# A change to a kernel

A Trainium2 kernel in raw Bass. Each change is traced through the code before it is run; then its result is given, and at the end why.

## The inputs

From the reference program:

~~~python
D_MODEL = 1024
BATCH = 1
SEQ = 1024
DEPTH = 1
GLA_HEADS = 4
GLA_DK = 64
GLA_DV = 128
GLA_RANK = 16
GLA_GATE_TEMP = 16.0
GLA_CHUNK = 64
GLA_WIDTH = GLA_HEADS * GLA_DV
DIFF_HEADS = 4
DIFF_DH = 64
DIFF_DV = 2 * DIFF_DH
DIFF_WIDTH = DIFF_HEADS * DIFF_DV
Q_BLOCK = 128
MIX_WIDTH = GLA_WIDTH + DIFF_WIDTH
REL_BUCKETS = 32
REL_MAX_DIST = 128
D_FF = 2816
CONV_WIDTH = 3
N_MOD = 6
EPS = 1e-6
IN_SIZES = (
    GLA_HEADS * GLA_DK,
    GLA_HEADS * GLA_DK,
    GLA_WIDTH,
    GLA_WIDTH,
    GLA_RANK,
    GLA_RANK,
    DIFF_HEADS * 2 * DIFF_DH,
    DIFF_HEADS * 2 * DIFF_DH,
    DIFF_WIDTH,
)
IN_TOTAL = sum(IN_SIZES)
_first_inputs = first_inputs
_narrow_inputs = first_inputs
DEPTH_2 = 2
GRID_W = 64
CTX_LEN = 256
MIX_WIDTH_2 = D_MODEL
S5_WIDTH = (3 * MIX_WIDTH_2) // 4
FNET_WIDTH = MIX_WIDTH_2 - S5_WIDTH
S5_H = 16
S5_GROUPS = S5_WIDTH // S5_H
S5_P = 64
FNET_GROUPS = 4
FNET_GW = FNET_WIDTH // FNET_GROUPS
POOL_WIDTH = MIX_WIDTH_2 // 2
CONV_K = 3
def setup_inputs(seed=0):
    out = dict(first_inputs(seed))
    for name, value in second_inputs(seed + 1).items():
        if name != "x":
            out[name + "_2"] = value
    return out
def setup_inputs(seed=0):
    import zlib
    import numpy as np
    out = dict(_drawn_inputs(seed))
    spreads = {}
    factors = {'diff_lambda_q1': 30.656,
     'diff_lambda_q2': 8.0,
     'ctx_2': 64.0,
     'c_ctx_2': 64.0,
     'norm_g_2': 8.0,
     'ada_b_2': 3.869,
     's5_lam_re_2': 64.0,
     's5_lam_im_2': 37.728,
     's5_log_step_2': 58.92,
     's5_b_re_2': 49.072,
     's5_b_im_2': 43.24,
     's5_c_re_2': 53.624,
     's5_c_im_2': 50.536,
     's5_d_2': 7.824,
     's5_glu_w_2': 2.905,
     's5_glu_b_2': 42.532,
     'pool_scale_2': 41.186,
     'final_g_2': 8.005}
    for name, (base, spread) in spreads.items():
        noise = np.random.default_rng([zlib.crc32(name.encode()), seed]).standard_normal(out[name].shape)
        drawn = base * np.exp(spread * noise) if base else spread * noise
        out[name] = __import__('jax').numpy.asarray(drawn.astype(out[name].dtype))
    for name, factor in factors.items():
        out[name] = (out[name] * factor).astype(out[name].dtype)
    return out
~~~

## The kernel

This version passes the check below. Parts that the changes do not touch are left out, as marked.

~~~python
import numpy as np
import concourse.bass as bass
from concourse import mybir
from contextlib import ExitStack
F32 = mybir.dt.float32
F32R = mybir.dt.float32r
ACT = mybir.ActivationFunctionType
ALU = mybir.AluOpType
P = 128
D = 1024
L = 1024
KD = D // P
LC = 256
LS = LC + L
BANK = 512
EPS = 1e-6
HEADS = 4
DK = 64
CHUNK = 64
NCHUNK = L // CHUNK
TT = L // P
GATE_TEMP = 16.0
LAMBDA_INIT = 0.2
BUCKETS = 32
# ... lines 25 to 31 left out
SP_ = 64
# ... lines 33 to 37 left out
MB = 3
# ... lines 39 to 54 left out
CONST = {}
# ... lines 56 to 63 left out
def in_pairs(engine, n, body, after_first=lambda: None):
# ... lines 65 to 79 left out
class Streams:
    def __init__(self, nc, ctx):
        self.staged = [ctx.enter_context(nc.sbuf_tensor(f"w_staged{s}", [P, D], F32)) for s in range(2)]
        self.hi = [ctx.enter_context(nc.sbuf_tensor(f"w_hi{s}", [P, D], F32R)) for s in range(2)]
        self.lo = [ctx.enter_context(nc.sbuf_tensor(f"w_lo{s}", [P, D], F32R)) for s in range(2)]
        self.loaded = [ctx.enter_context(nc.semaphore(f"w_loaded{s}")) for s in range(2)]
        self.hi_ready = ctx.enter_context(nc.semaphore("w_hi_ready"))
# ... lines 87 to 89 left out
        self.loads = [0, 0]
        self.ready = 0
        self.strips = 0
        self.taken = 0
def project(nc, st, name, weights, n, kb, rhs_hi, rhs_lo, tokens, evacuator, evacuate, store=None, before=(), beside=None, stats=None,
            after=None, ahead=(), tail=None):
    base, loads, taken, ready = st.strips, tuple(st.loads), st.taken, st.ready
# ... lines 97 to 101 left out
    with ExitStack() as ctx:
# ... lines 103 to 105 left out
        def _(sp):
# ... lines 107 to 111 left out
            def put(i):
                if store.back is not None and i:
                    take_back(i - 1)
                sp.wait_ge(st.evacuated, taken + i + 1)
# ... lines 116 to 121 left out
            for i in range(ready, len(units)):
                if i >= 2:
                    sp.wait_ge(st.split, base + i - 1)
                sp.dma_start(st.staged[i % 2][:, 0:widths[i]], units[i]).then_inc(st.loaded[i % 2], 16)
# ... lines 126 to 140 left out
        def _(act):
            def high(i):
                act.wait_ge(st.loaded[i % 2], loads[i % 2] + 16 * (i // 2) + 16)
                if i >= 2:
                    act.wait_ge(st.done, base + i - 1)
                nc.scalar.copy(st.hi[i % 2][:, 0:widths[i]], st.staged[i % 2][:, 0:widths[i]]).then_inc(st.hi_ready, 1)
            def settle(i):
                if evacuator == "scalar":
                    take_out(act, i)
                if stats is not None:
                    act.wait_ge(st.evacuated, taken + i + 1)
# ... lines 152 to 169 left out
        def _(pool):
# ... lines 171 to 173 left out
            for i in range(ready, len(units)):
                pool.wait_ge(st.hi_ready, base + i + 1)
# ... lines 176 to 183 left out
        def _(dve):
# ... lines 185 to 188 left out
            for i in range(n):
# ... lines 190 to 193 left out
                if after is not None:
                    dve.wait_ge(st.evacuated, taken + i + 1)
# ... lines 196 to 199 left out
        def _(pe):
# ... lines 201 to 216 left out
            for i in range(2, n):
                pe.wait_ge(st.split, base + i + 1)
                pe.wait_ge(st.evacuated, taken + i - 1)
# ... lines 220 to 225 left out
    st.ready = len(ahead)
    st.loads = [loads[0] + 16 * ((n + 1) // 2), loads[1] + 16 * (n // 2)]
def odd_mixer(nc, g, st, rhs_hi, rhs_lo, odd, proj, before, ahead):
    S = 4
# ... lines 230 to 235 left out
    base, loads, taken = st.strips, tuple(st.loads), st.taken
# ... lines 237 to 240 left out
    with ExitStack() as ctx:
# ... lines 242 to 244 left out
        loaded = ctx.enter_context(nc.semaphore("pool_loaded"))
# ... lines 246 to 252 left out
        def _(sp):
# ... lines 254 to 256 left out
            for i in range(2, n + 2):
                sp.wait_ge(st.split, base + i - 1)
                sp.dma_start(st.staged[i % 2][:, :], units[i]).then_inc(st.loaded[i % 2], 16)
        @block.scalar
        def _(act):
            def silu(k):
                i = FIRST_Z + k
                act.wait_ge(st.done, base + i + 1)
                if k == 0:
                    act.wait_ge(st.evacuated, taken + FIRST_Z)
# ... lines 267 to 271 left out
            def high(i):
                act.wait_ge(st.loaded[i % 2], loads[i % 2] + 16 * (i // 2) + 16)
                act.wait_ge(st.done, base + i - 1)
                nc.scalar.copy(st.hi[i % 2][:, :], st.staged[i % 2][:, :]).then_inc(st.hi_ready, 1)
# ... lines 276 to 286 left out
        def _(pool):
            for i in range(2, n + 2):
                pool.wait_ge(st.hi_ready, base + i + 1)
# ... lines 290 to 292 left out
        def _(pe):
# ... lines 294 to 317 left out
            for i in range(2, n):
                pe.wait_ge(st.split, base + i + 1)
                if i < FIRST_Z + 2:
                    pe.wait_ge(st.evacuated, taken + i - 1)
# ... lines 322 to 328 left out
        def _(dve):
# ... lines 330 to 335 left out
            def take_out(i):
# ... lines 337 to 341 left out
                elif w == "w_ox":
                    dve.wait_ge(st.evacuated, taken + i)
# ... lines 344 to 346 left out
            def windows(s):
                w = POOL_WINDOWS[s]
                dve.wait_ge(st.evacuated, taken + s + 1)
# ... lines 350 to 359 left out
            def convolve(j):
                cx, c = proj[:, S + j, :], conv[j]
                dve.wait_ge(st.evacuated, taken + S + 2 * j + 2)
# ... lines 363 to 380 left out
    st.ready = len(ahead)
    st.taken += FIRST_Z
    st.loads = [loads[0] + 16 * (n // 2), loads[1] + 16 * (n // 2)]
class Store:
    def __init__(self, nc, ctx, name, tokens, to, back=None):
# ... lines 386 to 388 left out
class Norms:
    def __init__(self, nc, ctx):
# ... lines 391 to 399 left out
        self.hi_ready = ctx.enter_context(nc.semaphore("norm_hi_ready"))
# ... lines 401 to 422 left out
    def __init__(self, nc, g, nm, ctx, name, x, kb, tokens, rstd=None, psum=None, squares=None, acc=None, cols=None):
# ... lines 424 to 496 left out
class ScaleSplit(Part):
# ... lines 498 to 500 left out
        self.weight, self.scale, self.shift, self.hi, self.lo = weight, scale, shift, hi, lo
# ... lines 502 to 508 left out
    def apply(self, dve):
        nc, nm, t = self.nc, self.nm, self.t
        for k in range(self.kb + 1):
# ... lines 512 to 516 left out
            if k:
                dve.wait_ge(nm.hi_ready, self.split0 + k)
# ... lines 519 to 523 left out
    def scalar(self, act):
        for k in range(self.kb):
            act.wait_ge(self.nm.scaled, self.scaled0 + k + 1)
            self.nc.scalar.activation(self.hi[:, k, :], self.t[k % 2], ACT.Identity, bias=self.shift[:, k:k + 1]).then_inc(self.nm.hi_ready, 1)
class RunningRms(InverseRms):
    def __init__(self, nc, g, nm, ctx, name, x, kb, tokens, psum, squares, cols=None):
# ... lines 530 to 544 left out
    def __init__(self, nc, g, nm, ctx, name, x, kb, weight, scale, shift, hi, lo, rms, t, summed=False):
# ... lines 546 to 565 left out
class SplitParts(Part):
    def __init__(self, nc, nm, x, kb, hi, lo):
        self.nc, self.nm, self.x, self.kb, self.hi, self.lo = nc, nm, x, kb, hi, lo
        self.split0 = nm.n_split
        nm.n_split += kb
    def scalar(self, act):
        def high(k, s, turn, first):
            self.nc.scalar.copy(strip(self.hi, k), strip(self.x, k)).then_inc(self.nm.hi_ready, 1)
        in_pairs(act, self.kb, high)
    def gpsimd(self, pool):
        def low(k, s, turn, first):
            pool.wait_ge(self.nm.hi_ready, self.split0 + k + 1)
# ... lines 578 to 581 left out
    def __init__(self, x, dram, loaded, scalar_reads=False):
        self.x, self.dram, self.loaded, self.scalar_reads = x, dram, loaded, scalar_reads
# ... lines 584 to 616 left out
    views, at = {}, 0
# ... lines 618 to 636 left out
        self.loaded = ctx.enter_context(nc.semaphore("s5_par_in_loaded"))
# ... lines 638 to 787 left out
def front(nc, g, st, nm, lam, x_in, mixed, cond):
    PIECES = 4
    HALF = KD // 2 * BANK
    with ExitStack() as ctx:
# ... lines 792 to 802 left out
        row = [ctx.enter_context(nc.sbuf_tensor(f"ada_row{s}", [P, BANK], F32)) for s in range(PIECES)]
# ... lines 804 to 814 left out
        def _(sp):
# ... lines 816 to 825 left out
            for i in range(2):
                sp.dma_start(st.staged[i][:, :], g.dram["w_in"][FIRST_STRIPS[i]]).then_inc(st.loaded[i], 16)
        @block.scalar
        def _(act):
# ... lines 830 to 844 left out
            for i in range(PIECES):
                act.wait_ge(half_done, 2 * i + 2)
                nc.scalar.copy(row[i][:, :], ps[i][:, :]).then_inc(row_ready, 1)
            for i in range(2):
                act.wait_ge(st.loaded[i], 16)
                nc.scalar.copy(st.hi[i][:, :], st.staged[i][:, :]).then_inc(st.hi_ready, 1)
            act.wait_ge(line.stored, 16)
        @block.gpsimd
        def _(pool):
            for i in range(2):
                pool.wait_ge(st.hi_ready, i + 1)
# ... lines 856 to 858 left out
        def _(pe):
            pe.wait_ge(silu_ready, 1)
            def piece(i):
# ... lines 862 to 898 left out
def projections(nc, g, st, x_in, qk, fwd, mixed, kst_tok, decay, norm, hi, lo, cond, image_stored):
# ... lines 900 to 906 left out
    PIECES = 8
# ... lines 908 to 911 left out
    base, loads = st.strips, tuple(st.loads)
    vtok = x_in[:, :, :].rearrange("p t (h n) -> p t h n", n=P)
# ... lines 914 to 920 left out
    with ExitStack() as ctx:
# ... lines 922 to 948 left out
        ident = g.consts[:, CONST["ident"]:CONST["ident"] + P]
# ... lines 950 to 953 left out
        def _(sp):
            def piece(p):
                for half in range(2):
                    h = 2 * p + half
                    sp.dma_start(w[h % 4], g.dram["w_ada"][FIRST + p, :, half * HALF:(half + 1) * HALF]).then_inc(w_loaded[h % 4], 16)
            for i, (name, j) in enumerate(UNITS):
                if i >= READY:
                    sp.wait_ge(st.split, base + i - 1)
                    sp.dma_start(st.staged[i % 2][:, :], g.dram[name][j]).then_inc(st.loaded[i % 2], 16)
                if i == 2:
# ... lines 964 to 967 left out
                    piece(0)
                    piece(1)
                if 6 <= i < 12:
                    sp.wait_ge(weighted, KD * (i - 5))
                    piece(i - 4)
# ... lines 973 to 976 left out
                if IMAGE <= i < IMAGE + TT * HEADS // 2:
# ... lines 978 to 982 left out
        def _(act):
            def take_out(j):
# ... lines 985 to 989 left out
                nc.scalar.copy(vT[j % 2], ps[(N_IN + j) % 2][:, :]).then_inc(v_taken, 1)
            def first_half(r, s, d):
# ... lines 992 to 995 left out
                nc.scalar.activation(z, ps_z, ACT.Identity, bias=g.vecs[:, at:at + 1]).then_inc(z_placed, 1)
# ... lines 997 to 999 left out
                nc.scalar.activation(nab, nab, ACT.Ln, bias=1.0).then_inc(logged, 1)
# ... lines 1001 to 1007 left out
            for i in range(READY, n):
                act.wait_ge(st.loaded[i % 2], loads[i % 2] + 16 * (i // 2) + 16)
                act.wait_ge(st.done, base + i - 1)
                nc.scalar.copy(st.hi[i % 2][:, :], st.staged[i % 2][:, :]).then_inc(st.hi_ready, 1)
# ... lines 1012 to 1017 left out
            take_out(2 * HEADS - 1)
        @block.gpsimd
        def _(pool):
            for i in range(READY, n):
                pool.wait_ge(st.hi_ready, base + i + 1)
                nc.gpsimd.tensor_tensor(st.lo[i % 2][:, :], st.staged[i % 2][:, :], st.hi[i % 2][:, :].bitcast(F32),
                                        ALU.subtract).then_inc(st.split, 1)
        @block.tensor
        def _(pe):
# ... lines 1027 to 1049 left out
            def turn_k(r):
# ... lines 1051 to 1055 left out
                for t in range(TT):
                    last = nc.tensor.transpose(ps_k[:, t, :], kst[:, t * P:(t + 1) * P], ident)
                last.then_inc(k_turned, 1)
            def turn_tiles(j):
# ... lines 1060 to 1064 left out
                for t in range(TT):
                    last = nc.tensor.transpose(ps_v[:, t, :], vT[j % 2][:, t * P:(t + 1) * P], ident)
# ... lines 1067 to 1090 left out
            turn_tiles(2 * HEADS - 1)
        @block.vector
        def _(dve):
# ... lines 1094 to 1136 left out
            def second_half(r, s, d):
# ... lines 1138 to 1140 left out
                nc.vector.scalar_tensor_tensor(q_in, q, DK ** -0.5, z, ALU.mult, ALU.mult).then_inc(scaled, 1)
# ... lines 1142 to 1157 left out
            for i in range(n):
                if i < N_IN:
                    place_strip(i)
                elif i > N_IN:
                    j = i - 1 - N_IN
                    dve.wait_ge(turned, j + 1)
                    nc.vector.tensor_copy(vtok[:, :, j, :], ps_v[:, :, :]).then_inc(stored, 1)
# ... lines 1165 to 1174 left out
            dve.wait_ge(turned, 2 * HEADS)
            nc.vector.tensor_copy(vtok[:, :, 2 * HEADS - 1, :], ps_v[:, :, :]).then_inc(stored, 1)
    st.strips += n
    st.ready = 0
    st.loads = [loads[0] + 16 * ((n + 1) // 2), loads[1] + 16 * (n // 2)]
def gla_mixer(nc, g, mixed, kd, vtok, qk, fwd, kst_tok, decay, states):
    STEPS = 2 * TT
    BATCH = STEPS // 2
    HALF = NCHUNK // 2
    UPDATES = ((0, 0), (0, 1), (2, 1), (2, 0), (1, 0), (1, 1), (3, 1), (3, 0))
    with ExitStack() as ctx:
# ... lines 1186 to 1190 left out
        ps_u = ctx.enter_context(nc.psum_tensor("ps_upd", [P, 2, BANK], F32))
        ps_a = ctx.enter_context(nc.psum_tensor("ps_att", [P, 2, BANK], F32))
        ps_o = [ctx.enter_context(nc.psum_tensor(f"ps_out{s}", [P, 2, BANK], F32)) for s in range(2)]
        ps_update = (ps_o[0], ps_o[1], ps_u, ps_o[0], ps_u, ps_u, ps_u, ps_u)
# ... lines 1195 to 1211 left out
        ident = g.consts[:, CONST["ident"]:CONST["ident"] + P]
        masks = g.consts[:, CONST["mask_fwd"]:CONST["mask_fwd"] + 2 * P].unsqueeze(1).to_broadcast([P, 2, 2 * P])
        block = ctx.enter_context(nc.Block())
        def gated_qk(d, s, h):
            row, by_dir = slice(DK * h, DK * h + DK), qk if d else fwd
            return by_dir[row, s, :], by_dir[row, 2 + s, :]
        def slots(b):
            return ps_o[b % 2][:, :, 0:2 * P]
        @block.sync
        def _(sp):
# ... lines 1222 to 1224 left out
            back(kd[:, :, :], 8, 4, qd_loaded)
# ... lines 1226 to 1230 left out
        def _(act):
            act.wait_ge(rg_loaded, 16)
            for h in range(HEADS):
                nc.scalar.activation(mixed[:, h, :], mixed[:, h, :], ACT.Silu).then_inc(silu_ready, 1)
            def square(n):
# ... lines 1236 to 1238 left out
                for h in range(2):
                    col = 4 * (n // 2) + 2 * h + n % 2
                    nc.scalar.activation(junk[:, 2 * (n % 2) + h, :], ps_o[n // 2 % 2][:, h, (n % 2) * P:(n % 2 + 1) * P], ACT.Square,
# ... lines 1242 to 1250 left out
        def _(pool):
            for h in range(HEADS):
# ... lines 1253 to 1256 left out
        def _(pe):
            def update(u):
                c, half = UPDATES[u]
                if u >= 3:
                    pe.wait_ge(chained, consumed[u])
                for n in range(HALF * half, HALF * half + HALF):
                    tile, row, at = n // 2, CHUNK * (n % 2), (n // 2 % 4) * P
                    for h in range(2):
                        last = nc.tensor.matmul(ps_update[u][DK * h:DK * h + DK, n % 2, at:at + P],
                                                kst_tok[c][row:row + CHUNK, tile * P + DK * h:tile * P + DK * h + DK],
                                                vtok[row:row + CHUNK, tile, 2 * (c % 2) + h, :], start=True, stop=True)
                last.then_inc(updated, 1)
            def scores(n):
                s, t = n // TT, n % TT
# ... lines 1271 to 1278 left out
            def outputs(n):
                s, t = n // TT, n % TT
# ... lines 1281 to 1283 left out
                o, at = ps_o[n // 2 % 2], (n % 2) * P
                for h in range(2):
                    for d in range(2):
                        nc.tensor.matmul(o[:, h, at:at + P], att[n % 2][:, h, d, :], vtok[:, t, 2 * s + h, :],
                                         start=(d == 0), stop=False)
                if n == TT:
                    pe.wait_ge(chained, 4 * NCHUNK)
                for d in range(2):
                    for c in range(2):
                        for h in range(2):
                            row, tok = slice(DK * h, DK * h + DK), t * P + c * CHUNK
                            last = nc.tensor.matmul(o[c * CHUNK:(c + 1) * CHUNK, h, at:at + P], gated_qk(d, s, h)[0][:, tok:tok + CHUNK],
                                                    states[row, 2 * d + s, 2 * t + c, :], start=False, stop=(d == 1))
                last.then_inc(done, 1)
            def turn(b):
                pe.wait_ge(scaled, b + 1)
                for j in range(2):
                    for h in range(2):
                        last = nc.tensor.transpose(ps_o[b % 2][:, h, j * P:(j + 1) * P], o_n[b % 2][:, h, j, :], ident)
# ... lines 1303 to 1320 left out
        def _(dve):
# ... lines 1322 to 1355 left out
            def gate(b):
                s, at = 2 * b // TT, (2 * b % TT) * P
                here = mixed[:, 2 * s:2 * s + 2, at:at + 2 * P]
                dve.wait_ge(turned, b + 1)
                if 2 * b % TT == 0:
# ... lines 1361 to 1384 left out
class BiasLine:
    def __init__(self, nc, g, ctx, onehot, line):
        self.nc, self.g, self.onehot, self.line = nc, g, onehot, line
        self.table = ctx.enter_context(nc.sbuf_tensor("rel_table", [BUCKETS, HEADS], F32))
        self.loaded = g.early("bias_loaded")
# ... lines 1390 to 1395 left out
    def tensor(self, pe, ps):
        pe.wait_ge(self.loaded, 32)
        for i, a in enumerate(range(0, LINE, BANK)):
            last = self.nc.tensor.matmul(ps[32 * i:32 * i + HEADS, 0:BANK], self.table[:, :], self.onehot[:, a:a + BANK], start=True, stop=True)
        last.then_inc(self.looked_up, 1)
    def scalar(self, act, ps):
        act.wait_ge(self.looked_up, 1)
        for i, a in enumerate(range(0, LINE, BANK)):
            self.nc.scalar.copy(self.line[:, a:a + BANK], ps[32 * i:32 * i + HEADS, 0:BANK]).then_inc(self.copied, 1)
# ... lines 1405 to 1407 left out
def bias_image(g, engine, image_stored, piece):
    t, h = piece // HEADS, piece % HEADS
    rows = bass.AP(tensor=g.dram["line"].tensor, offset=h * LINE + L - P - t * P, ap=[[LINE, 1], [1, P], [1, L]])
    engine.dma_start(g.dram["bias"][h:h + 1, t * P:(t + 1) * P, :], rows).then_inc(image_stored, 16)
def diff_lambda(nc, g, lam, ctx):
    rows = ctx.enter_context(nc.sbuf_tensor("lambda_rows", [P, 4, DK], F32))
    prod = ctx.enter_context(nc.sbuf_tensor("lambda_prod", [P, DK], F32))
    dots = ctx.enter_context(nc.sbuf_tensor("lambda_dots", [P, 2], F32))
    loaded = g.early("lambda_loaded")
    by_dve = g.early("lambda_by_dve")
    by_act = g.early("lambda_by_act")
    def load(act):
        act.dma_start(rows[:, :, :].rearrange("p a d -> p (a d)"), g.dram["lambda"].to_broadcast([P, 4 * DK])).then_inc(loaded, 16)
# ... lines 1421 to 1435 left out
class Positions(Part):
    def __init__(self, nc, g, ctx, room):
        self.nc, self.g = nc, g
        self.row, self.part, self.step = room[:, 0, :].bitcast(mybir.dt.int32), room[:, 1, :].bitcast(mybir.dt.int32), room[:, 2:4, :]
        self.loaded = g.early("pos_loaded")
        self.by_dve = g.early("pos_by_dve")
    def sync(self, sp):
        sp.dma_start(self.row, self.g.dram["positions"]).then_inc(self.loaded, 16)
    def vector(self, dve):
# ... lines 1445 to 1447 left out
        v.tensor_scalar(part[:, :], self.row[:, :], 12, None, ALU.arith_shift_right).then_inc(by_dve, 1)
# ... lines 1449 to 1451 left out
        v.tensor_scalar(part[:, :], self.row[:, :], 4095, None, ALU.bitwise_and).then_inc(by_dve, 1)
# ... lines 1453 to 1462 left out
def general_bias(nc, g, image_stored):
    EDGES = BUCKETS - 1
    HALF = BUCKETS // 2
    C = 2 + HEADS + (EDGES - 1) * (HEADS + 1)
    with ExitStack() as ctx:
        def tile(name, shape, dt=F32):
            return ctx.enter_context(nc.sbuf_tensor(name, shape, dt))
        pos_k, pos_q = tile("pos_k", [P, L], mybir.dt.int32), tile("pos_q", [P, TT], mybir.dt.int32)
        part_k, part_q = tile("pos_part_k", [P, L], mybir.dt.int32), tile("pos_part_q", [P, TT], mybir.dt.int32)
        k_hi, k_lo, q_hi, q_lo = tile("pos_k_hi", [P, L]), tile("pos_k_lo", [P, L]), tile("pos_q_hi", [P, TT]), tile("pos_q_lo", [P, TT])
        table, rise = tile("bias_table", [P, BUCKETS, HEADS]), tile("bias_rise", [P, EDGES, HEADS])
        edges = tile("bias_edges", [P, EDGES])
        rel, past, bias = tile("bias_rel", [P, L]), tile("bias_past", [P, L]), tile("bias_tile", [P, HEADS, L])
        loaded = g.early("general_loaded")
# ... lines 1477 to 1481 left out
        def _(sp):
            uneven = sp.value_load(g.uneven[0:1, 0:1], min_val=0, max_val=1)
            with sp.If(uneven > 0):
                sp.dma_start(pos_k[:, :], g.dram["positions"].to_broadcast([P, L])).then_inc(loaded, 16)
                sp.dma_start(pos_q[:, :], g.dram["pos_columns"]).then_inc(loaded, 16)
                sp.dma_start(table[:, :, :].rearrange("p b h -> p (b h)"), g.dram["rel_row"].to_broadcast([P, BUCKETS * HEADS])).then_inc(loaded, 16)
                sp.dma_start(edges[:, :], g.dram["edges"].to_broadcast([P, EDGES])).then_inc(loaded, 16)
                sp.wait_ge(image_stored, 16 * TT * HEADS)
                for t in range(TT):
                    sp.wait_ge(by_dve, (t + 1) * C)
                    sp.dma_start(g.dram["bias"][:, t * P:(t + 1) * P, :].rearrange("h p k -> p h k"), bias[:, :, :]).then_inc(stored, 16)
                sp.wait_ge(stored, 16 * TT)
        @block.vector
        def _(dve):
            v = nc.vector
            uneven = dve.value_load(g.uneven[0:1, 0:1], min_val=0, max_val=1)
            with dve.If(uneven > 0):
# ... lines 1499 to 1513 left out
                for t in range(TT):
# ... lines 1515 to 1522 left out
                    for h in range(HEADS):
                        v.tensor_scalar(bias[:, h, :], rel[:, :], 0.0, rise[:, 0, h:h + 1], ALU.mult, ALU.add).then_inc(by_dve, 1)
                    with dve.Fori(1, EDGES) as j:
                        done = j * (HEADS + 1) + (at + 2 + HEADS - (HEADS + 1))
                        dve.wait_ge(by_dve, done)
                        v.tensor_scalar(past[:, :], rel[:, :], edges[:, bass.ds(j, 1)], None, ALU.is_ge).then_inc(by_dve, 1)
                        dve.wait_ge(by_dve, done + 1)
                        for h in range(HEADS):
                            v.scalar_tensor_tensor(bias[:, h, :], past[:, :], rise[:, bass.ds(j, 1), h], bias[:, h, :],
                                                   ALU.mult, ALU.add).then_inc(by_dve, 1)
def diff_attention(nc, g, st, mixed, kd, vtok, lam, image_stored):
    N = HEADS * TT
    base, loads = st.strips, tuple(st.loads)
    with ExitStack() as ctx:
        def tile(name, shape):
            return ctx.enter_context(nc.sbuf_tensor(name, shape, F32))
        def pair(name, shape):
            return [tile(f"{name}{s}", shape) for s in range(2)]
        bias, qs, e = pair("att_bias", [P, L]), pair("att_q", [P, P]), pair("att_s", [P, 2, L])
        a, aT = pair("att_a", [P, L]), pair("att_aT", [P, TT, P])
# ... lines 1543 to 1551 stand in the diff
        biased = g.early("att_biased")
        lowered = g.early("att_lowered")
        exped = g.early("att_exped")
        weighed = g.early("att_weighed")
        joined = g.early("att_joined")
        turned = g.early("att_turned")
        copied = g.early("att_copied")
        summed = g.early("att_summed")
        taken = g.early("att_taken")
        squared = g.early("att_squared")
        factored = g.early("att_factored")
        rooted = g.early("att_rooted")
        scaled = g.early("att_scaled")
        turned_back = g.early("att_turned_back")
# ... lines 1566 to 1581 stand in the diff
                h, t = n // TT, n % TT
                if n >= 2:
# ... lines 1584 to 1604 stand in the diff
                pe.wait_ge(joined, n + 1)
                if n:
                    pe.wait_ge(copied, n)
                for k in range(TT):
                    last = nc.tensor.transpose(ps_t[:, k, :], a[n % 2][:, k * P:(k + 1) * P], ident)
                last.then_inc(turned, 1)
            def multiply(n):
                h = n // TT
                pe.wait_ge(copied, n + 1)
# ... lines 1614 to 1620 stand in the diff
                if n + 1 < N:
                    scores(n + 1)
                if n >= 2:
                    multiply(n - 2)
                if 1 <= n <= N:
                    turn(n - 1)
            pe.wait_ge(biased, 2 * N)
            for h in range(HEADS):
                pe.wait_ge(scaled, h + 1)
# ... lines 1630 to 1636 stand in the diff
            def take_turned(n):
                act.wait_ge(turned, n + 1)
                if n >= 2:
                    act.wait_ge(summed, n - 1)
                nc.scalar.copy(aT[n % 2][:, :, :], ps_t[:, :, :]).then_inc(copied, 1)
            def square(n):
                act.wait_ge(taken, n + 1)
# ... lines 1644 to 1652 stand in the diff
                    for i in range(2):
                        nc.scalar.activation(e[n % 2][:, i, :], e[n % 2][:, i, :], ACT.Exp, bias=low[:, n, i:i + 1],
# ... lines 1655 to 1660 stand in the diff
            nc.scalar.activation(fac[:, :], fac[:, :], ACT.Sqrt).then_inc(rooted, 1)
# ... lines 1662 to 1668 stand in the diff
            def add_bias(n):
                dve.wait_ge(scored, n + 1)
                dve.wait_ge(bias_loaded[n % 2], 16 * (n // 2) + 16)
# ... lines 1672 to 1678 stand in the diff
            def join(n):
                dve.wait_ge(exped, 2 * n + 2)
                nc.vector.reciprocal(inv[:, n, :], total[:, n, :]).then_inc(weighed, 1)
                dve.wait_ge(weighed, 2 * n + 1)
                nc.vector.scalar_tensor_tensor(ratio[:, n:n + 1], total[:, n, 0:1], inv[:, n, 1:2], lam, ALU.mult, ALU.mult).then_inc(weighed, 1)
                dve.wait_ge(weighed, 2 * n + 2)
                if n >= 2:
                    dve.wait_ge(turned, n - 1)
                nc.vector.scalar_tensor_tensor(a[n % 2][:, :], e[n % 2][:, 1, :], ratio[:, n:n + 1], e[n % 2][:, 0, :],
# ... lines 1688 to 1694 stand in the diff
                if 1 <= n <= N:
                    join(n - 1)
                if n >= 3:
                    take(n - 3)
            dve.wait_ge(squared, N)
            nc.vector.tensor_tensor(g2[:, :], inv[:, :, 0], inv[:, :, 0], ALU.mult).then_inc(factored, 1)
            dve.wait_ge(factored, 1)
            nc.vector.scalar_tensor_tensor(fac[:, :], ss[:, :], 1.0 / P, g2[:, :], ALU.mult, ALU.mult).then_inc(factored, 1)
            dve.wait_ge(factored, 2)
            nc.vector.tensor_scalar(fac[:, :], fac[:, :], EPS, None, ALU.add).then_inc(factored, 1)
            dve.wait_ge(rooted, 1)
            nc.vector.reciprocal(fac[:, :], fac[:, :]).then_inc(factored, 1)
            dve.wait_ge(factored, 4)
            nc.vector.scalar_tensor_tensor(fac[:, :], fac[:, :], LAMBDA_INIT - 1.0, inv[:, :, 0], ALU.mult, ALU.mult).then_inc(factored, 1)
            dve.wait_ge(factored, 5)
            dve.wait_ge(taken, N)
            for h in range(HEADS):
                rows = slice(h * TT, (h + 1) * TT)
                nc.vector.tensor_tensor(o[:, rows, :], o[:, rows, :], fac[:, rows].unsqueeze(2).to_broadcast([P, TT, P]),
                                        ALU.mult).then_inc(scaled, 1)
    st.ready = 2
class ChunksBack:
    def __init__(self, nc, g, ctx, u, norm, spilled, most, last):
        self.nc, self.g, self.u, self.norm, self.spilled, self.most, self.last = nc, g, u, norm, spilled, most, last
# ... lines 1719 to 1730 left out
class StepMatrices:
    N = GROUPS // MB
    OPS = 12
    def __init__(self, nc, g, ctx, room, par):
# ... lines 1735 to 1747 left out
        self.taken = ctx.enter_context(nc.semaphore("s5_taken"))
# ... lines 1749 to 1753 left out
    def store_cp(self, sp, b):
        half = slice((b % 2) * MB, (b % 2 + 1) * MB)
        sp.wait_ge(self.by_pool, self.OPS * (b + 1))
        sp.dma_start(self.g.dram["cp"][b // 2, :, :, half, :], self.cp[:, :, :, 1:1 + CT, :].rearrange("p c i e h -> p c i (e h)")
                     ).then_inc(self.cp_stored, 16)
    def store_rest(self, sp, b):
        sp.wait_ge(self.bt_out, b + 1)
        sp.dma_start(self.g.dram["bt"][b // 2, b % 2, :, :], self.bt[:, :, :, :].rearrange("p c i n -> p (c i n)")).then_inc(self.bt_stored, 16)
        sp.wait_ge(self.taken, 2 * b + 2)
# ... lines 1763 to 1768 left out
    def make_skip(self, pool):
        d = self.g.vecs[0:SH, VEC["s5_d"]:VEC["s5_d"] + GROUPS].unsqueeze(2).to_broadcast([SH, GROUPS, SH])
        eye = self.g.consts[0:SH, CONST["ident"]:CONST["ident"] + SH].unsqueeze(1).to_broadcast([SH, GROUPS, SH])
# ... lines 1772 to 1799 left out
    def turn(self, pe, b, ps):
        pe.wait_ge(self.by_pool, self.OPS * (b + 1))
        for c in range(2):
            for i in range(MB):
                last = self.nc.tensor.transpose(self.turned_view(ps)[:, c, i, :], self.bp[:, c, i].rearrange("p j h -> p (j h)"),
                                                self.g.consts[:, CONST["ident"]:CONST["ident"] + P])
        last.then_inc(self.turned, 1)
    def take_turned(self, act, b, ps):
# ... lines 1808 to 1810 left out
        self.nc.scalar.copy(self.bt[:, :, :, :], self.turned_view(ps)).then_inc(self.bt_out, 1)
    def tap(self, pe, b, ps):
        for i in range(MB):
            for c, name in enumerate(("bb_re", "bb_im")):
                for d, a in ((0, 0), (1, SLOTS - CT)):
                    row = slice(SP_ * d, SP_ * d + SP_)
                    last = self.nc.tensor.matmul(self.tap_view(ps, d)[:, i, :], self.of[name][row, b * MB + i, :],
                                                 self.cp[row, c, i, a:a + CT, :].rearrange("p e h -> p (e h)"),
                                                 start=(c == 0), stop=(c == 1))
        last.then_inc(self.tapped, 1)
    def take_taps(self, dve, b, ps):
# ... lines 1822 to 1831 left out
        v.tensor_tensor(here, kt[0][:, :, 0:SH], self.skip[:, b * MB:(b + 1) * MB, :], ALU.add).then_inc(self.taken, 1)
        dve.wait_ge(self.taken, 2 * b + 1)
        v.tensor_tensor(here, here, kt[1][:, :, P - SH:P], ALU.add).then_inc(self.taken, 1)
class SecondAda:
    FIRST = 12
    PIECES = 12
# ... lines 1838 to 1844 left out
        self.loaded = [ctx.enter_context(nc.semaphore(f"ada2_loaded{s}")) for s in range(2)]
# ... lines 1846 to 1877 left out
        at = MB * P + 8 * (p % 2) + 4 * c
# ... lines 1879 to 1888 left out
        at = 4 * (self.FIRST + p)
# ... lines 1890 to 1892 left out
def gated_ffn(nc, g, st, x, hi, lo, ps_dn, before, t_gate, t_val, a_hi, a_lo, mats, ada, ahead, ps_up, context, into):
    base, loads = st.strips, tuple(st.loads)
# ... lines 1895 to 1909 left out
    with ExitStack() as ctx:
        centred = ctx.enter_context(nc.semaphore("ff_centred"))
# ... lines 1912 to 1924 left out
        def _(sp):
            ada.load(sp, 0)
            ada.load(sp, 1)
            for i in range(2, n + 2):
                sp.wait_ge(st.split, base + i - 1)
                sp.dma_start(st.staged[i % 2][:, :], units[i]).then_inc(st.loaded[i % 2], 16)
# ... lines 1931 to 1942 left out
        def _(pool):
            mats.make_skip(pool)
            for i in range(2, n + 2):
                pool.wait_ge(st.hi_ready, base + i + 1)
                nc.gpsimd.tensor_tensor(st.lo[i % 2][:, :], st.staged[i % 2][:, :], st.hi[i % 2][:, :].bitcast(F32),
# ... lines 1948 to 1958 left out
        def _(pe):
# ... lines 1960 to 1991 left out
            for j in range(1, KF):
                pe.wait_ge(st.split, base + gate_unit(j) + 1)
                pe.wait_ge(tapped, 4 * j - 2)
                if 2 <= j <= mats.N + 1:
                    pe.wait_ge(mats.taken, 2 * (j - 1))
# ... lines 1997 to 2032 left out
        def _(act):
            def high(i):
                act.wait_ge(st.loaded[i % 2], loads[i % 2] + 16 * (i // 2) + 16)
                act.wait_ge(st.done, base + i - 1)
                nc.scalar.copy(st.hi[i % 2][:, :], st.staged[i % 2][:, :]).then_inc(st.hi_ready, 1)
            def centre(j, which, t):
# ... lines 2039 to 2045 left out
                nc.scalar.activation(t[:, :], ps_up[which][:, :], ACT.Identity, scale=tap(1, col),
                                     bias=g.vecs[:, at:at + 1]).then_inc(centred, 1)
            before.scalar(act)
            for j in range(KF):
# ... lines 2050 to 2066 left out
                nc.scalar.copy(a_hi[j % 2][:, :], t_val[:, :]).then_inc(a_high, 1)
# ... lines 2068 to 2123 left out
    st.ready = len(ahead)
    st.loads = [loads[0] + 16 * (n // 2), loads[1] + 16 * (n // 2)]
# ... lines 2126 to 2169 left out
class ContextNorm:
# ... lines 2171 to 2176 left out
        self.loaded = ctx.enter_context(nc.semaphore("context_loaded"))
# ... lines 2178 to 2213 left out
    def place(self, pe, ps):
        pe.wait_ge(self.inverted, 2)
        for j in range(LC // P):
            last = self.nc.tensor.matmul(ps[:, j * P:(j + 1) * P], self.cols[:, j:j + 1].to_broadcast([P, P]),
                                         self.g.consts[:, CONST["ident"]:CONST["ident"] + P], start=True, stop=True)
# ... lines 2219 to 2227 left out
class SplitContext(Part):
    def __init__(self, nc, ctx, xc, hi, lo):
        self.nc, self.xc, self.hi, self.lo = nc, xc, hi, lo
        self.high = ctx.enter_context(nc.semaphore("context_high"))
        self.low = ctx.enter_context(nc.semaphore("context_low"))
    def scalar(self, act):
        self.nc.scalar.copy(self.hi, self.xc).then_inc(self.high, 1)
# ... lines 2235 to 2244 left out
def scan_and_outputs(nc, g, f, st, u, hist, hi, lo, over_hi, over_lo, back, bt_loaded):
    N, UP = GROUPS // GB, GROUPS // MB
    S = 2
    n = S + KD
    base, loads, taken = st.strips, tuple(st.loads), st.taken
# ... lines 2250 to 2256 left out
    HT = TT // 2
# ... lines 2258 to 2276 left out
        at = (c * MB + i) * P
        return (room if b >= slots else first_room)[b % slots][:, at // LC, at % LC:at % LC + P]
    def u_tile(i, t, width=P):
        at = t * P
        return u_f[:, i * PER + at // LC, at % LC:at % LC + width]
    with ExitStack() as ctx:
        t1 = ctx.enter_context(nc.sbuf_tensor("s5_t1", [P, 2, GROUPS], F32))
        t2 = ctx.enter_context(nc.sbuf_tensor("s5_t2", [P, 2, GROUPS], F32))
        ps_a = ctx.enter_context(nc.psum_tensor("ps_updates", [P, 2, 2, BANK], F32))
# ... lines 2286 to 2301 left out
        loaded = [ctx.enter_context(nc.semaphore(f"s5_out_loaded{s}")) for s in range(2)]
# ... lines 2303 to 2313 left out
        def _(sp):
            def weights(i, s):
                sp.dma_start(st.staged[s][:, :], g.dram["w_fz"][i]).then_inc(st.loaded[s], 16)
# ... lines 2317 to 2320 left out
            def put(j, s):
                sp.wait_ge(st.evacuated, taken + j + (S + 1))
# ... lines 2323 to 2328 left out
            for i in range(2):
                sp.wait_ge(st.split, base + n - 1 + i)
                sp.dma_start(st.staged[i][:, 0:width], g.dram["w_glu"][i]).then_inc(st.loaded[i], 16)
# ... lines 2332 to 2334 left out
            for i in range(2 * S):
                row = slice(64 * (i % 2), 64 * (i % 2) + 64)
                sp.dma_start(fw[row, i // 2, 64 * (i % 2):64 * (i % 2) + 64], g.dram["fnet_w"][i]).then_inc(w_loaded, 16)
# ... lines 2338 to 2364 left out
        def _(pool):
# ... lines 2366 to 2369 left out
            for i in range(2):
                pool.wait_ge(st.hi_ready, base + n + i + 1)
# ... lines 2372 to 2374 left out
        def _(pe):
            def strip_products(i, s, first):
                pe.wait_ge(st.split, base + i + 1)
                if not first:
                    pe.wait_ge(st.evacuated, taken + i - 1)
# ... lines 2380 to 2402 left out
            pe.wait_ge(st.evacuated, taken + n)
# ... lines 2404 to 2450 left out
        def half(rows, c, k):
# ... lines 2452 to 2457 left out
        def _(act):
            def high(i, s, turn, width=D):
                act.wait_ge(st.loaded[s], turn * 16 + (loads[s] + 32))
                act.wait_ge(st.done, i + (base - 1))
                nc.scalar.copy(st.hi[s][:, 0:width], st.staged[s][:, 0:width]).then_inc(st.hi_ready, 1)
# ... lines 2463 to 2468 left out
            for i in range(S):
                high(i + S, i, 0)
                nc.scalar.copy(u_f[:, i * PER:(i + 1) * PER, :], ps_b[:, i, :].rearrange("p (a t) -> p a t", t=LC)).then_inc(st.evacuated, 1)
# ... lines 2472 to 2479 left out
            nc.scalar.copy(u_m[:, :, 1:LC + 1], u_f[:, PER - 1::PER, :][:, :, ::-1]).then_inc(by_act, 1)
            nc.scalar.copy(u_m[:, :, LC + 1:HALF], u_f[:, PER - 2::PER, 1:LC][:, :, ::-1]).then_inc(by_act, 1)
            act.wait_ge(by_pe, 1)
            nc.scalar.copy(mixed, ps_w).then_inc(by_act, 1)
            nc.scalar.mul(minus, ps_w[:, 1, :, :], -1.0).then_inc(by_act, 1)
            for t in range(HT):
                act.wait_ge(by_pe, 2 + t)
                nc.scalar.copy(tok(t), ps_t[t % 2]).then_inc(by_act, 1)
            act.wait_ge(by_pe, FNET_IN)
            nc.scalar.copy(at_half, ps_t[0][0:1, 0, :, :]).then_inc(by_act, 1)
            act.wait_ge(by_pe, FNET_OUT)
            nc.scalar.copy(odd_part, ps_y[:, :, HALF:L - 1]).then_inc(by_act, 1)
# ... lines 2492 to 2513 left out
        def _(dve):
# ... lines 2515 to 2527 left out
            def low_part(i):
                dve.wait_ge(st.hi_ready, base + i + 1)
# ... lines 2530 to 2568 left out
    st.ready = 2
    st.taken += n
    st.loads = [loads[0] + 16 * (n // 2), loads[1] + 16 * (n // 2)]
class LoadGelu(Part):
    def __init__(self, nc, g, nm, ctx, ya, hi, lo):
        self.nc, self.g, self.nm, self.ya, self.hi, self.lo = nc, g, nm, ya, hi, lo
        self.loaded = [ctx.enter_context(nc.semaphore(f"ya_loaded{k}")) for k in range(K5)]
# ... lines 2576 to 2585 left out
    def scalar(self, act):
        for k in range(K5):
            act.wait_ge(self.loaded[k], 16)
            self.nc.scalar.copy(self.plain(self.hi, k), self.in_order(k)).then_inc(self.nm.hi_ready, 1)
    def gpsimd(self, pool):
        def low(k, s, turn, first):
            pool.wait_ge(self.nm.hi_ready, self.split0 + k + 1)
# ... lines 2593 to 2622 left out
def build(nc, dram, stop=None):
    g, f = Tiles(), Tiles()
    g.dram = dram
    whole = ExitStack()
    with whole:
        def tile(ctx, name, shape, dt=F32, side="left"):
# ... lines 2629 to 2641 left out
        x_spilled, z_loaded, yf_loaded = semaphore("x_spilled"), semaphore("z_loaded"), semaphore("yf_loaded")
# ... lines 2643 to 2658 left out
        def into(out, at=0):
# ... lines 2660 to 2668 left out
        vtok = x_in[:, :, :].rearrange("p t (h n) -> p t h n", n=P)
        tile(whole, "to_line", [P, TO_LINE])
        st = Streams(nc, whole)
# ... lines 2672 to 2685 left out
        with ExitStack() as attending:
            kd = tile(attending, "kd", [P, HEADS, L])
# ... lines 2688 to 2718 left out
            a_hi, a_lo = ([tile(ctx, f"ff_{n}{s}", [P, L], F32R) for s in range(2)] for n in ("hi", "lo"))
# ... lines 2720 to 2765 left out
        with ExitStack() as ctx:
            ya, sig = tile(ctx, "ya", [P, K5, L]), tile(ctx, "glu", [P, K5, L])
            yf = tile(ctx, "y_fnet", [P, KD - K5, L])
            loads = (LoadStrips(x[:, :, :], g.dram["z"].rearrange("k p t -> (k p) t"), z_loaded),
# ... lines 2770 to 2817 left out
def _bucket(rel):
    half, exact, far = BUCKETS // 2, BUCKETS // 4, 128
# ... lines 2820 to 2825 left out
    at = np.arange(P)
# ... lines 2827 to 2841 left out
    both = np.stack([np.cos(turn), -np.sin(turn)]) / np.sqrt(L * 64.0)
# ... lines 2843 to 2875 left out
    d["w_out"] = _strips(a["w_out"][0])
# ... lines 2877 to 2902 left out
    dram = {n: nc.dram_tensor(f"in_{n}", v.shape, mybir.dt.int32 if v.dtype == np.int32 else F32, kind="ExternalInput").ap() for n, v in arrays.items()}
# ... lines 2904 to 2914 left out
~~~

## The check

Each version is built for the chip and then run in the instruction-level simulator with its race detector on. The run must end, and the outputs must be finite and agree with the reference within bounds. A version can fail by a data race, a semaphore race, a deadlock, NaN or inf, wrong values, a read of memory that it has not written, or a refusal by the build. The simulator fills memory that was never written with NaN and refuses most reads of bytes that still belong to an earlier tile.

## Change 1, to the kernel above

~~~diff
--- before.py
+++ after.py
@@ -1543,9 +1543,10 @@
         o, junk = tile("att_o", [P, N, P]), tile("att_sq", [P, 2, P])
         top, low, total, inv = (tile(f"att_{n}", [P, N, 2]) for n in ("top", "low", "total", "inv"))
         ratio, ss, fac, g2 = (tile(f"att_{n}", [P, N]) for n in ("ratio", "ss", "fac", "g2"))
-        ps_s = ctx.enter_context(nc.psum_tensor("ps_s", [P, 2, L], F32))
+        ps_s = ctx.enter_context(nc.psum_tensor("ps_s", [P, 5, BANK], F32))
         ps_t = ctx.enter_context(nc.psum_tensor("ps_aT", [P, TT, P], F32))
-        ps_o = [ctx.enter_context(nc.psum_tensor(f"ps_o{s}", [P, BANK], F32)) for s in range(2)]
+        ps_out = ctx.enter_context(nc.psum_tensor("ps_o", [P, BANK], F32))
+        ps_o = [ps_out[:, s * P:(s + 1) * P] for s in range(2)]
         bias_loaded = [g.early(f"att_bias_loaded{s}") for s in range(2)]
         q_ready = g.early("att_q_ready")
         scored = g.early("att_scored")
@@ -1566,16 +1567,21 @@
         placed = g.early("att_placed")
         ident = g.consts[:, CONST["ident"]:CONST["ident"] + P]
         block = ctx.enter_context(nc.Block())
+        def score_bank(n, i, piece):
+            return piece + (2 + n % 2 if i else 0)
+        def score_map(n, i):
+            at = score_bank(n, i, 0)
+            return ps_s[:, at:at + 2, :].rearrange("p a n -> p (a n)")
         @block.sync
         def _(sp):
-            for i in range(2):
-                sp.dma_start(st.staged[i][:, :], g.dram["w_out"][i]).then_inc(st.loaded[i], 16)
             sp.wait_ge(image_stored, 16 * TT * HEADS)
             rows = g.dram["bias"].rearrange("h r k -> (h r) k")
             for n in range(N):
                 if n >= 2:
                     sp.wait_ge(biased, 2 * n - 2)
                 sp.dma_start(bias[n % 2][:, :], rows[n * P:(n + 1) * P, :]).then_inc(bias_loaded[n % 2], 16)
+                if 2 <= n < 4:
+                    sp.dma_start(st.staged[n - 2][:, :], g.dram["w_out"][n - 2]).then_inc(st.loaded[n - 2], 16)
         @block.gpsimd
         def _(pool):
             for n in range(N):
@@ -1584,21 +1590,22 @@
                     pool.wait_ge(scored, n - 1)
                 nc.gpsimd.tensor_scalar(qs[n % 2][:, ::-1], mixed[:, HEADS + h, t * P:(t + 1) * P], DK ** -0.5, None,
                                         ALU.mult).then_inc(q_ready, 1)
-                if 4 <= n < 6:
-                    pool.wait_ge(st.hi_ready, base + n - 3)
-                    nc.gpsimd.tensor_tensor(st.lo[n - 4][:, :], st.staged[n - 4][:, :], st.hi[n - 4][:, :].bitcast(F32),
+                if 8 <= n < 10:
+                    pool.wait_ge(st.hi_ready, base + n - 7)
+                    nc.gpsimd.tensor_tensor(st.lo[n - 8][:, :], st.staged[n - 8][:, :], st.hi[n - 8][:, :].bitcast(F32),
                                             ALU.subtract).then_inc(st.split, 1)
         @block.tensor
         def _(pe):
             def scores(n):
                 h = n // TT
                 pe.wait_ge(q_ready, n + 1)
-                if n:
-                    pe.wait_ge(biased, 2 * n)
-                for at in range(0, L, BANK):
+                for half in range(2):
+                    if n:
+                        pe.wait_ge(biased, 2 * n - 1 + half)
                     for i in range(2):
-                        row = slice(DK * i, DK * i + DK)
-                        last = nc.tensor.matmul(ps_s[:, i, at:at + BANK], qs[n % 2][row, :], kd[row, h, at:at + BANK],
+                        row, piece = slice(DK * i, DK * i + DK), half ^ (i * n % 2)
+                        at = piece * BANK
+                        last = nc.tensor.matmul(ps_s[:, score_bank(n, i, piece), :], qs[n % 2][row, :], kd[row, h, at:at + BANK],
                                                 start=True, stop=True)
                 last.then_inc(scored, 1)
             def turn(n):
@@ -1614,7 +1621,7 @@
                 if n >= 2:
                     pe.wait_ge(taken, n - 1)
                 for k in range(TT):
-                    last = nc.tensor.matmul(ps_o[n % 2][:, 0:P], aT[n % 2][:, k, :], vtok[:, k, HEADS + h, :], start=(k == 0), stop=(k == TT - 1))
+                    last = nc.tensor.matmul(ps_o[n % 2], aT[n % 2][:, k, :], vtok[:, k, HEADS + h, :], start=(k == 0), stop=(k == TT - 1))
                 last.then_inc(summed, 1)
             scores(0)
             for n in range(N + 2):
@@ -1630,7 +1637,7 @@
                 if h >= 2:
                     pe.wait_ge(placed, h - 1)
                 for t in range(TT):
-                    last = nc.tensor.transpose(ps_s[:, h % 2, t * P:(t + 1) * P], o[:, h * TT + t, :], ident)
+                    last = nc.tensor.transpose(ps_s[:, 2 * (h % 2) + t // 4, t % 4 * P:t % 4 * P + P], o[:, h * TT + t, :], ident)
                 last.then_inc(turned_back, 1)
         @block.scalar
         def _(act):
@@ -1644,9 +1651,6 @@
                 if n >= 2:
                     act.wait_ge(squared, n - 1)
                 nc.scalar.activation(junk[:, n % 2, :], o[:, n, :], ACT.Square, accum_out=ss[:, n:n + 1]).then_inc(squared, 1)
-            for i in range(2):
-                act.wait_ge(st.loaded[i], loads[i] + 16)
-                nc.scalar.copy(st.hi[i][:, :], st.staged[i][:, :]).then_inc(st.hi_ready, 1)
             for n in range(N + 4):
                 if n < N:
                     act.wait_ge(lowered, n + 1)
@@ -1655,6 +1659,9 @@
                                              accum_out=total[:, n, i:i + 1]).then_inc(exped, 1)
                 if 1 <= n <= N:
                     take_turned(n - 1)
+                if 4 <= n < 6:
+                    act.wait_ge(st.loaded[n - 4], loads[n - 4] + 16)
+                    nc.scalar.copy(st.hi[n - 4][:, :], st.staged[n - 4][:, :]).then_inc(st.hi_ready, 1)
                 if n >= 4:
                     square(n - 4)
             act.wait_ge(factored, 3)
@@ -1662,7 +1669,7 @@
             for h in range(HEADS):
                 act.wait_ge(turned_back, h + 1)
                 nc.scalar.mul(mixed[:, HEADS + h, :].rearrange("p (t c) -> p t c", c=P)[:, :, ::-1],
-                              ps_s[:, h % 2, :].rearrange("p (t c) -> p t c", c=P),
+                              ps_s[:, 2 * (h % 2):2 * (h % 2) + 2, :].rearrange("p a (t c) -> p (a t) c", c=P),
                               g.vecs[:, VEC["diff_norm"]:VEC["diff_norm"] + 1]).then_inc(placed, 1)
         @block.vector
         def _(dve):
@@ -1672,7 +1679,7 @@
                 if n >= 2:
                     dve.wait_ge(joined, n - 1)
                 for i in range(2):
-                    nc.vector.tensor_tensor_reduce(e[n % 2][:, i, :], ps_s[:, i, :], bias[n % 2][:, :], 1.0, -3.0e38,
+                    nc.vector.tensor_tensor_reduce(e[n % 2][:, i, :], score_map(n, i), bias[n % 2][:, :], 1.0, -3.0e38,
                                                    ALU.add, ALU.max, top[:, n, i:i + 1]).then_inc(biased, 1)
                 dve.wait_ge(biased, 2 * n + 2)
                 nc.vector.tensor_scalar(low[:, n, :], top[:, n, :], -1.0, None, ALU.mult).then_inc(lowered, 1)
@@ -1688,7 +1695,7 @@
                                                ALU.mult, ALU.subtract).then_inc(joined, 1)
             def take(n):
                 dve.wait_ge(summed, n + 1)
-                nc.vector.tensor_copy(o[:, n, :], ps_o[n % 2][:, 0:P]).then_inc(taken, 1)
+                nc.vector.tensor_copy(o[:, n, :], ps_o[n % 2]).then_inc(taken, 1)
             for n in range(N + 3):
                 if n < N:
                     add_bias(n)
~~~

### Trace

1. Hunks in order.
 - PSUM: `ps_s` goes from `[P, 2, L]` to `[P, 5, BANK]`. The two bank-sized `ps_o` tensors become two 128-column slices of one `ps_out`.
 - Helpers `score_bank` and `score_map` are new.
 - SP: the `w_out` loads into `st.staged` move from the front to trips 2 and 3.
 - Pool: the `st.lo` split moves from trips 4, 5 to 8, 9.
 - PE: `scores` is split into two halves with waits `2n - 1` and `2n`; the bank choice alternates with n.
 - PE: `multiply` targets `ps_o[n % 2]`, now a slice. The final transposes index `ps_s` by bank.
 - ACT: the `st.hi` copies move into trips 4 and 5. The final `mul` reads two banks through a rearranged view.
 - DVE: `add_bias` reads `score_map(n, i)`; `take` reads the slice.

2. PSUM space: `ps_s` takes 5 banks, `ps_t` at 8*128*4 = 4096 bytes takes 2, and `ps_out` takes 1. The total is 8 banks, 16 KiB per partition, which fits exactly. Before it was 4 + 2 + 2.

3. Score banks by hand. `i * n % 2` parses as `(i * n) % 2`.
 - n=0: half 0 writes banks 0 and 2, half 1 writes 1 and 3. Map 0 is banks 0-1, map 1 is banks 2-3.
 - n=1: half 0 has i=0 on bank 0, and i=1 with piece 1 on bank 1+3 = 4. Half 1 has bank 1, and piece 0 on bank 3. Map 1 is banks 3-4.
 - n=2 repeats n=0.
 Each i=1 piece carries `kd` columns `at = piece * BANK` and lands in the matching half of `score_map`, so values sit in the right order.

4. Can half 0 overwrite scores still being read? For n=1 the wait is `biased >= 1`, so the i=0 reduce of trip 0 is complete, while the i=1 reduce may be reading banks 2-3. PE writes 0 and 4: disjoint banks. For n=2 the wait is 3; DVE may read banks 3-4, and PE writes 0 and 2. Half 1 waits for 4, so both reduces are complete. For n=31 (N=32) the waits are 61 and 62, with writes 0 and 4 against reads 2-3. Bank 4 at n=3 was last read by trip 1, complete before biased 4. The wait `biased, 2 * n - 1 + half` closes this, by bank as well as by byte.

5. Does `scored` still cover all four matmuls? The increment is on the last one. TensorE matmuls complete in program order, so one increment is enough.

6. Moved weight loads. SP trip 2 waits `biased >= 2`, loads `bias[0]`, then `staged[0]`; trip 3 does `staged[1]`. ACT trips 4 and 5 wait `loaded[n - 4]` at +16, copy to `hi`, and increment `hi_ready` to base+1 and base+2. Pool trips 8 and 9 wait `base + n - 7` = base+1 and base+2. These match. Could a cycle form? ACT trip 4 needs only SP trip 2; Pool trip 8 needs ACT trip 4, and its own q waits for scored 7, which needs q_ready 7 at most. SP and ACT never wait on Pool's later work in return. No cycle. The total increments are unchanged, so the exit values that `st.ready = 2` relies on hold.

7. Final transposes: t=0..3 go to bank 2(h%2), t=4..7 to the next. The `mul` view flattens `a t` with a stride of 512 and t stride of 128, which is one uniform step, and order is kept. The first writes follow `biased >= 2N`, and reuse at h=2 waits `placed >= 1`, so h=0 is read first. Bank 4 is unused here.

8. `ps_o` now: both slots are in one bank, columns 0-127 and 128-255. Does `start=True` for slot 1 damage slot 0? It clears written-bits across the bank and not data. The groups run one after another on PE, each finished before the next opens, so no partial sum is lost. Values survive on that count.

9. Who orders PE's write of one slot against DVE's read of the other? `multiply(m)` waits `copied >= m+1` and, from m=2, `taken >= m-1`, meaning `take(m-2)`. `take(m-1)` waits `summed >= m`, meaning `multiply(m-1)`. So is `take(m-1)` ordered with `multiply(m)` by some other path? At m=5, PE trip 7 runs `scores(8)`, whose strongest wait is `biased >= 16`, which is `add_bias(7)`. DVE trip 7 is add_bias(7), join(6), take(4). Thus take(4) comes after the event PE waited on. `copied >= 6` comes from `take_turned(5)`, which needs turned 6, hence joined 6, hence join(5) in DVE trip 6, also before take(4). `take_turned(5)` also waits `summed >= 4`, a PE event. `taken >= 4` covers takes 0..3 only. Nothing makes multiply(5) follow take(4), and take(4) itself waits only for summed 5, behind add_bias(7) and join(6), which do not need multiply(5), so nothing makes it finish first or start after multiply(5).

10. First and last trips. m=1: PE trip 3 runs scores(4) with biased 8, then multiply(1) with copied 2 and no `taken` wait; take(0) is in DVE trip 3 after add_bias(3) and join(2). Unordered. m=31: PE trip 33 waits copied 32, which leads back to join(31) in DVE trip 32; take(30) is in trip 33. Unordered again. Every pair from m=1 to 31 has this shape.

11. Is that a fault when the bytes are disjoint? The Trainium skill's PSUM page says TensorE writing and VectorE reading one bank and quadrant collide even at disjoint columns, and asks for guarding by bank, not address. Previously the two slots were separate bank-sized tensors, so the `taken, n - 1` wait sufficed. Now both accesses cover all 128 partitions of the same bank. How often they overlap in time is less clear: PE runs long fp32 score matmuls between, and `take` is short, so on a steady schedule the read may finish first. The lack of an ordering edge does not depend on that.

12. Operands: matmul into a 128-column fp32 PSUM slice, a VectorE copy out of it, and a ScalarE read of PSUM are legal. No DMA or Pool operand touches PSUM.

13. Weighing: the score banks, staged weights, final views and space all close. The remaining fault is the shared `ps_out` bank, with PE's `multiply(m)` beside DVE's `take(m-1)` guarded only by `taken >= m-1`. Values would be right if the checker looked only at bytes, so some chance of a pass stays. The forecast is a data race of the PSUM bank kind.

Verdict before the run: it fails with a data race (chance of passing: 36 in 100).

### Result

The version failed with a data race.

~~~text
PsumBankConflict: PSUM bank conflict (core 0): PE WRITE(ps_o) and the earlier DVE READ(ps_o) both use PSUM bank 7, partitions 0-31, and nothing orders them: the earlier instruction is DVE instruction #319 and engine PE is only synchronized with DVE instructions through #314.
Prior Instruction I-5163 : DVE TensorCopy wait:S[att_summed]>=1 out=[dt.float32@att_o_set:[[4096, 128], [1, 128]]] in=[dt.float32@ps_o_set:[[512, 128], [1, 128]]]  update:S[att_taken]++1
Current Instruction I-3979 :  PE Matmult wait:S[att_copied]>=2 out=[dt.float32@ps_o_set+128:[[512, 128], [1, 128]]] in=[dt.float32@x_in_set+512:[[8192, 128], [1, 128]], dt.float32@att_aT1_set:[[1024, 128], [1, 128]]] start_tensor_calc=True stop_tensor_calc=False tile_size=(128, 128) tile_position=(0, 0) 
~~~

## Trying a fix

Steps 9 to 11 found this fault: `ps_o_set+128` with `copied >= 2` is `multiply(1)`, the `TensorCopy` with `summed >= 1` is `take(0)`, and both use bank 7. One bank needs the previous copy finished, so `multiply(n)` must count `taken >= n`, starting at n = 1.

~~~diff
--- before.py
+++ after.py
@@ -1619,6 +1619,6 @@
                 h = n // TT
                 pe.wait_ge(copied, n + 1)
-                if n >= 2:
-                    pe.wait_ge(taken, n - 1)
+                if n:
+                    pe.wait_ge(taken, n)
                 for k in range(TT):
                     last = nc.tensor.matmul(ps_o[n % 2], aT[n % 2][:, k, :], vtok[:, k, HEADS + h, :], start=(k == 0), stop=(k == TT - 1))
~~~

`take(n - 1)` now precedes `multiply(n)`, and `summed` orders the other direction, so bank 7 alternates. The new risk is a cycle. `take(n - 1)` is in DVE trip n + 2, behind `add_bias(n + 2)` and `join(n + 1)`. These need `scores(n + 2)` from PE trip n + 1 and `turn(n - 1)` from PE trip n, both before `multiply(n)`. No space changes; a fault hidden in the final transposes remains the smaller risk. Chance of passing: 92 in 100.

The patched version passed the check.

The run confirms that the longer `taken` wait leaves no reported conflict; the patched version was not run on a chip. It cures the fault. It gives up the overlap of `multiply(n)` with `take(n - 1)`, so a second slot in that bank buys no overlap there. `ps_s`, `ps_t` and `ps_out` fill the 8 banks, so a bank per slot would need space taken from `ps_s` or `ps_t`. No run tested the score banks or moved loads alone.

## Why change 1 failed

The rule is in the message and in the Trainium skill's PSUM page: guard by bank and quadrant, not address. That page measured colliding accesses giving error 1004 and wrong data, so a chip is harmed when the two overlap in time. Before the change each slot was a `[P, BANK]` tensor of its own, and `taken, n - 1` had only same-slot reuse to cover.

The trace in hindsight. The forecast was right. Steps 9 to 11 decided it, and step 10 names the reported pair.

Step 6 is false in "ACT trip 4 needs only SP trip 2": the copy sits behind `act.wait_ge(lowered, n + 1)`, here 5, which needs the bias load of SP trip 4. That wait needs only q_ready 5. The copy also sits behind take_turned(3), whose turn(3) follows scores(5) and so needs q_ready 6. Pool signals both before its trip 8, so the absence of a cycle stands.

Step 13 left open whether the check looks only at bytes. The result settles that it looks at banks. The failing run did not test the score banks or the moved loads to the end; the patched version keeps them unchanged and passed.

To carry over. When PSUM buffers that had a bank each are packed as column slices of one bank, recheck every wait of the writing engine: unless another edge orders the two, it must now cover the other slot's reader in the same quadrants too, which here means `taken` one higher and from the second `multiply` on.
